# A change to a kernel

A Trainium2 kernel in Tile. Each change is traced through the code before it is run; then its result is given, and at the end why.

## The inputs

From the reference program:

~~~python
D_MODEL = 1024
BATCH = 1
SEQ = 512
DEPTH = 1
DN_HEADS = 8
DN_HEAD_DIM = 128
DN_DIM = DN_HEADS * DN_HEAD_DIM
DN_CHUNK = 64
CONV_WIDTH = 4
SGU_GROUPS = 8
SGU_GROUP_DIM = 128
SGU_DIM = SGU_GROUPS * SGU_GROUP_DIM
SGU_CHUNK = 128
N_GROUPS = 4
EXPERTS_PER_GROUP = 4
N_EXPERTS = N_GROUPS * EXPERTS_PER_GROUP
TOP_K_IN_GROUP = 2
EXPERT_FF = 256
DEEPNORM_ALPHA = (2.0 * DEPTH) ** 0.25
DEEPNORM_BETA = (8.0 * DEPTH) ** -0.25
LN_EPS = 1e-5
NORM_EPS = 1e-6
PROJ_SIZES = (3 * DN_DIM, DN_DIM, DN_HEADS, DN_HEADS, 2 * SGU_DIM, D_MODEL, D_MODEL)
PROJ_DIM = sum(PROJ_SIZES)
kernel_name = "hybrid_deltanet_sgu_hmoe_deepnorm"
_drawn_inputs = setup_inputs
def setup_inputs(seed: int = 0) -> dict:
    key = jax.random.key(seed)
    ks = jax.random.split(key, 24)
    f32 = jnp.float32
    nrm = lambda k, shape, scale: jax.random.normal(k, shape, f32) * scale
    dt = jnp.exp(jax.random.uniform(ks[4], (DEPTH, DN_HEADS), f32,
                                    minval=float(np.log(1e-3)), maxval=float(np.log(1e-1))))
    return {
        "x": nrm(ks[0], (BATCH, SEQ, D_MODEL), 1.0),
        "w_in": nrm(ks[1], (DEPTH, D_MODEL, PROJ_DIM), D_MODEL ** -0.5),
        "conv_w": nrm(ks[2], (DEPTH, CONV_WIDTH, 3 * DN_DIM), CONV_WIDTH ** -0.5),
        "a_log": jnp.log(jax.random.uniform(ks[3], (DEPTH, DN_HEADS), f32, minval=1.0, maxval=16.0)),
        "dt_bias": dt + jnp.log(-jnp.expm1(-dt)),
        "dn_norm_g": 1.0 + nrm(ks[5], (DEPTH, DN_HEAD_DIM), 0.1),
        "w_dn_out": nrm(ks[6], (DEPTH, DN_DIM, D_MODEL), DN_DIM ** -0.5),
        "sgu_ln_g": 1.0 + nrm(ks[7], (DEPTH, SGU_DIM), 0.1),
        "sgu_ln_b": nrm(ks[8], (DEPTH, SGU_DIM), 0.02),
        "spatial_w": nrm(ks[9], (DEPTH, SGU_GROUPS, SGU_CHUNK, SGU_CHUNK), 0.05),
        "spatial_b": 1.0 + nrm(ks[10], (DEPTH, SGU_GROUPS, SGU_CHUNK), 0.1),
        "w_sgu_out": nrm(ks[11], (DEPTH, SGU_DIM, D_MODEL), SGU_DIM ** -0.5),
        "w_out": nrm(ks[12], (DEPTH, D_MODEL, D_MODEL), D_MODEL ** -0.5 * DEEPNORM_BETA),
        "ln1_g": 1.0 + nrm(ks[13], (DEPTH, D_MODEL), 0.1),
        "ln1_b": nrm(ks[14], (DEPTH, D_MODEL), 0.02),
        "router_group_w": nrm(ks[15], (DEPTH, D_MODEL, N_GROUPS), D_MODEL ** -0.5),
        "router_group_b": nrm(ks[16], (DEPTH, N_GROUPS), 0.01),
        "router_expert_w": nrm(ks[17], (DEPTH, D_MODEL, N_EXPERTS), D_MODEL ** -0.5),
        "router_expert_b": nrm(ks[18], (DEPTH, N_EXPERTS), 0.01),
        "expert_w_gate": nrm(ks[19], (DEPTH, N_EXPERTS, D_MODEL, EXPERT_FF), D_MODEL ** -0.5),
        "expert_w_up": nrm(ks[20], (DEPTH, N_EXPERTS, D_MODEL, EXPERT_FF), D_MODEL ** -0.5),
        "expert_w_down": nrm(ks[21], (DEPTH, N_EXPERTS, EXPERT_FF, D_MODEL), EXPERT_FF ** -0.5 * DEEPNORM_BETA),
        "ln2_g": 1.0 + nrm(ks[22], (DEPTH, D_MODEL), 0.1),
        "ln2_b": nrm(ks[23], (DEPTH, D_MODEL), 0.02),
    }
def setup_inputs(seed=0):
    import zlib
    import numpy as np
    out = dict(_drawn_inputs(seed))
    spreads = {}
    factors = {'dn_norm_g': 2.798,
     'sgu_ln_g': 5.025,
     'sgu_ln_b': 45.889,
     'spatial_b': 2.847,
     'router_group_b': 26.886,
     'router_expert_b': 29.559,
     'ln2_b': 2.925}
    for name, (base, spread) in spreads.items():
        noise = np.random.default_rng([zlib.crc32(name.encode()), seed]).standard_normal(out[name].shape)
        drawn = base * np.exp(spread * noise) if base else spread * noise
        out[name] = __import__('jax').numpy.asarray(drawn.astype(out[name].dtype))
    for name, factor in factors.items():
        out[name] = (out[name] * factor).astype(out[name].dtype)
    return out
~~~

## The kernel

This version passes the check below. Parts that the changes do not touch are left out, as marked.

~~~python
import math
from contextlib import ExitStack
import numpy as np
import concourse.bass as bass
import concourse.tile as tile
from concourse import mybir
from concourse._compat import with_exitstack
F32 = mybir.dt.float32
F32R = mybir.dt.float32r
F16 = mybir.dt.float16
BF16 = mybir.dt.bfloat16
I32 = mybir.dt.int32
AF = mybir.ActivationFunctionType
ALU = mybir.AluOpType
AX = mybir.AxisListType
D = 1024
S = 512
NT = 4
H = 8
KT = 8
NE = 16
FF = 256
ALPHA = 2.0 ** 0.25
LN_EPS = 1e-5
NORM_EPS = 1e-6
NEG = -1e30
CAP = 128
# ... lines 28 to 30 left out
def body(ctx: ExitStack, tc: tile.TileContext, P: dict, out, dbg=None):
    nc = tc.nc
    dbg = dbg or {}
    V, A, G, T, SP = nc.vector, nc.scalar, nc.gpsimd, nc.tensor, nc.sync
    psA = ctx.enter_context(tc.tile_pool(name="psA", bufs=4, space=bass.MemoryType.PSUM))
    psB = ctx.enter_context(tc.tile_pool(name="psB", bufs=4, space=bass.MemoryType.PSUM))
    dram = ctx.enter_context(tc.tile_pool(name="dram", bufs=1, space=bass.MemoryType.DRAM))
    AKB = 196
# ... lines 39 to 42 left out
    base = -(-first // 32) * 32
    uid = [0]
    def place(off, n, dt, parts=128):
# ... lines 46 to 52 left out
    def reg(kb, *shape, dt=F32):
        n = int(np.prod(shape))
        o = int(round(kb * 256))
        assert o + n <= n_all, (kb, shape)
        return shaped(place(o, n, dt), shape)
    def regr(kb, *shape):
        return reg(kb, *shape, dt=F32R)
    def both(kb, *shape):
        return reg(kb, *shape), regr(kb, *shape)
    f_ = lambda ap: ap.bitcast(F32)
    def pa():
        t = psA.tile([128, 512], F32, name="pa")
        return t
    def pb():
        t = psB.tile([128, 512], F32, name="pb")
        return t
    def v3(ap, b=128):
        return ap.rearrange("p (a b) -> p a b", b=b)
    coff = [AKB * 256]
    def carve(off, shape, dt, parts=128):
        half = dt in (F16, BF16)
        n = int(np.prod(shape))
        w = (n + 1) // 2 if half else n
        assert off + w <= n_all, (off, shape)
        return shaped(place(off, n, dt, parts), shape), off + -(-w // 8) * 8
    def cst(*shape, dt=F32, parts=128):
        ap, coff[0] = carve(coff[0], shape, dt, parts)
        return ap
    def temps(kb, limit_kb):
        o = [int(kb * 256)]
        def get(*shape, dt=F32, parts=128):
            ap, o[0] = carve(o[0], shape, dt, parts)
            assert o[0] <= limit_kb * 256, (kb, o)
            return ap
        return get
    et = temps(168, 184)
    jp = et(128, dt=I32)
    G.iota(jp, pattern=[[1, 128]], base=0, channel_multiplier=-1)
    ident = cst(128)
    V.tensor_scalar(ident, jp, 0.0, None, op0=ALU.is_equal)
    def bcast(src_ap, n):
        return bass.AP(tensor=src_ap.tensor, offset=src_ap.offset, ap=[[0, 128], [1, n]])
# ... lines 95 to 105 left out
    WRAW = [32, 40, 48]
    WHI = [56, 64]
# ... lines 108 to 110 left out
    def split(raw, lo, hi, eng="v"):
        A.activation(hi, raw, AF.Copy)
        sub(eng, lo, raw, hi)
    def wload(src, eng="v"):
        i = wcnt[0]
        wcnt[0] += 1
        raw, lo = both(WRAW[i % 3], KT, 256)
        hi = regr(WHI[i % 2], KT, 256)
# ... lines 119 to 135 left out
    V.tensor_scalar(upper, jp, 0.0, None, op0=ALU.is_ge)
# ... lines 137 to 139 left out
    V.tensor_scalar(mask_i, jp, 0.0, NEG, op0=ALU.is_lt, op1=ALU.mult)
# ... lines 141 to 150 left out
    def mm3(o, lh, ll, rh, rl, first, last):
        T.matmul(o, lh, rh, start=first, stop=False)
        T.matmul(o, lh, rl, start=False, stop=False)
        T.matmul(o, ll, rh, start=False, stop=last)
# ... lines 155 to 162 left out
    def tok_tile(w, i, lh=None, ll=None):
        whi, wlo = w
        p = pa()
        ts = slice(i * 128, (i + 1) * 128)
# ... lines 167 to 173 left out
    for k in range(KT):
        mm3(p[:16], wabh[:, k, :], wabl[:, k, :], XHI[:, k, :], XLO[:, k, :], k == 0, k == KT - 1)
    abT = et(S, parts=16)
    A.activation(abT, p[:16], AF.Copy)
    p = pb()
    pab = p[:, :64].rearrange("p (c a) -> p a c", a=16)
    for i in range(NT):
        T.transpose(p[:, i * 16:(i + 1) * 16], abT[:, i * 128:(i + 1) * 128], ident[:16, :16])
    B8 = lambda ap: ap[:, :, None].to_broadcast([128, H, NT])
    beta = cst(*HC)
    A.activation(beta, pab[:, 8:16], AF.Sigmoid)
    sx, se, su, sl = (et(*HC) for _ in range(4))
    V.tensor_tensor(sx, pab[:, 0:8], B8(dtb), ALU.add)
    A.activation(se, sx, AF.Abs)
    A.activation(se, se, AF.Exp, scale=-1.0)
    V.tensor_scalar(su, se, 1.0, None, op0=ALU.add)
# ... lines 190 to 192 left out
    V.tensor_scalar(su, su, 1.0, None, op0=ALU.subtract)
    V.tensor_tensor(su, se, su, ALU.subtract)
    V.tensor_tensor(sl, sl, su, ALU.add)
    V.scalar_tensor_tensor(sl, sx, 0.0, sl, op0=ALU.max, op1=ALU.add)
# ... lines 197 to 200 left out
    p = pb()
# ... lines 202 to 206 left out
    ngc, nG, Gc, GL, kd = (cst(*HC) for _ in range(5))
# ... lines 208 to 211 left out
    V.tensor_tensor(kd, gl, gc, ALU.subtract)
    A.activation(kd, kd, AF.Exp)
    p = pb()
    T.transpose(p[:32, :128], gc.rearrange("p a b -> p (a b)"), ident)
    gcT = et(128, parts=32)
    V.tensor_copy(gcT, p[:32, :128])
    gcd = dram.tile([32, 128], F32, name="gcd")
    SP.dma_start(gcd, gcT)
    QK = reg(136, NT, H, 128)
    DM = QK
    for c in range(NT):
        src = bass.AP(tensor=gcd.tensor, offset=gcd.offset + c * 128, ap=[[0, 128], [NT * 128, H], [1, 128]])
        SP.dma_start(DM[:, c], src)
        G.tensor_tensor(DM[:, c], DM[:, c], mask_i[:, None, :].to_broadcast([128, 8, 128]), ALU.add)
    for c in range(NT):
        for h in range(H):
            A.activation(DM[:, c, h], DM[:, c, h], AF.Exp, bias=ngc[:, h, c:c + 1])
    KTr = reg(72, H, S)
    QTr = reg(88, H, S)
    VT = reg(104, NT, H, 128)
    AT = reg(120, NT, H, 128)
    XM = reg(152, NT, H, 128)
    YM = reg(168, NT, H, 128)
    CONV = [192, 194]
    ccnt = [0]
    def scratch(*shape):
        ccnt[0] += 1
        return reg(CONV[ccnt[0] % 2], *shape)
    def conv_silu(p, n, dst):
        acc = scratch(S)
        wc = lambda j: colT[:, j * 24 + n:j * 24 + n + 1]
        A.activation(acc, p, AF.Copy, scale=wc(3))
        for s in (1, 2, 3):
            V.scalar_tensor_tensor(acc[:, s:], p[:, :S - s], wc(3 - s), acc[:, s:], op0=ALU.mult, op1=ALU.add)
        A.activation(dst, acc, AF.Silu)
    ssk = cst(*HC)
# ... lines 248 to 253 stand in the diff
        for j in range(2):
            h = cch * 2 + j
            p = chan_tile(w, j)
            conv_silu(p, 8 + h, KTr[:, h])
            p = pb()
            for c in range(NT):
                kc = KTr[:, h, c * 128:(c + 1) * 128]
                T.matmul(p[:, c * 128:(c + 1) * 128], kc, kc, start=True, stop=True)
            for c in range(NT):
                V.scalar_tensor_tensor(dscr, p[:, c * 128:(c + 1) * 128], 1.0, ident, op0=ALU.mult, op1=ALU.mult,
# ... lines 264 to 270 left out
    ADt = reg(164, 32, 32)
    PRD = reg(160, 1024)
    XD = reg(184, 32, 32)
    XDT = reg(188, 32, 32)
    dA = dram.tile([4, 32, 32, 32], F32, name="dA")
    dX = dram.tile([4, 32, 32, 32], F32, name="dX")
    dY = dram.tile([4, 32, 32, 32], F32, name="dY")
# ... lines 278 to 280 left out
    for j in range(4):
        ps_ = slice(32 * j, 32 * j + 32)
        SP.dma_start(dA[j].rearrange("u s t -> s u t"), ATu[ps_, :, ps_])
        SP.dma_start(ADt[ps_], dA[j])
        G.memset(ATu[ps_, :, ps_], 0.0)
    for c in range(2):
        G.memset(XM[:, c], 0.0)
    G.memset(YM, 0.0)
# ... lines 289 to 291 left out
    def inv_step(t):
        prd = PRD[:, :t * t].rearrange("p (s j) -> p s j", j=t)
        V.tensor_tensor(prd, XD[:, :t, :t], ADt[:, :t, t:t + 1].to_broadcast([128, t, t]), ALU.mult)
        V.tensor_reduce(XD[:, t, :t], prd.rearrange("p s j -> p j s"), axis=AX.X, op=ALU.add, negate=True)
# ... lines 296 to 298 left out
    for c in range(2, NT):
        G.memset(XM[:, c], 0.0)
    for j in range(4):
        ps_ = slice(32 * j, 32 * j + 32)
        SP.dma_start(dX[j], XD[ps_])
        SP.dma_start(XMu[ps_, :, ps_], dX[j].rearrange("u t s -> t u s"))
        SP.dma_start(dY[j], XDT[ps_])
        SP.dma_start(YMu[ps_, :, ps_], dY[j].rearrange("u s t -> s u t"))
    rs, rsi = cst(*HC), cst(*HC)
# ... lines 308 to 311 left out
    V.tensor_scalar(rs, rs, 0.5, None, op0=ALU.mult)
    for cch in range(4):
        w = wload(wcol("q", cch), "g")
        for j in range(2):
            h = cch * 2 + j
            p = chan_tile(w, j)
            conv_silu(p, h, QTr[:, h])
            p = pb()
            for c in range(NT):
                T.transpose(p[:, c * 128:(c + 1) * 128], QTr[:, h, c * 128:(c + 1) * 128], ident)
            for c in range(NT):
                A.activation(dsc2, p[:, c * 128:(c + 1) * 128], AF.Square, accum_out=ssq[:, h, c:c + 1])
            p = pb()
# ... lines 325 to 328 left out
    for cch in range(4):
# ... lines 330 to 344 left out
    for c in range(NT):
        for hh in range(2):
            hs = slice(hh * 4, hh * 4 + 4)
# ... lines 348 to 354 left out
            A.activation(qm, v3(p), AF.Copy)
            src = ym
            for it in range(3):
                p = pb()
                for u in range(4):
                    T.matmul(p[:, u * 128:(u + 1) * 128], qm[:, u], src[:, u], start=True, stop=True)
                dst = at if it == 2 else zm
                V.tensor_tensor(dst, ym, v3(p), ALU.subtract)
                src = dst
    SS = reg(184, H, 128)
    QS = reg(188, H, 128)
    KD = reg(192, H, 128)
    B128 = lambda ap: ap[:, :, None].to_broadcast([128, 4, 128])
    for c in range(NT):
        cs = slice(c * 128, (c + 1) * 128)
        if c < NT - 1:
            for hh in range(2):
                hs = slice(hh * 4, hh * 4 + 4)
                p = pb()
                for u in range(4):
                    T.transpose(p[:, u * 128:(u + 1) * 128], KTr[:, hh * 4 + u, cs], ident)
                V.tensor_tensor(KD[:, hs], v3(p), B128(kd[:, hs, c]), ALU.mult)
        for hh in range(2):
            hs = slice(hh * 4, hh * 4 + 4)
            if c > 0:
                p = pb()
                for u in range(4):
                    T.matmul(p[:, u * 128:(u + 1) * 128], KTr[:, hh * 4 + u, cs], SS[:, hh * 4 + u], start=True, stop=True)
                for u in range(4):
                    h = hh * 4 + u
                    V.scalar_tensor_tensor(VT[:, c, h], p[:, u * 128:(u + 1) * 128], nG[:, h, c:c + 1], VT[:, c, h],
                                           op0=ALU.mult, op1=ALU.add)
                p = pb()
                for u in range(4):
                    T.matmul(p[:, u * 128:(u + 1) * 128], QTr[:, hh * 4 + u, cs], SS[:, hh * 4 + u], start=True, stop=True)
                for u in range(4):
                    h = hh * 4 + u
                    A.activation(QS[:, h], p[:, u * 128:(u + 1) * 128], AF.Copy, scale=Gc[:, h, c:c + 1])
            p = pb()
            for u in range(4):
                T.matmul(p[:, u * 128:(u + 1) * 128], AT[:, c, hh * 4 + u], VT[:, c, hh * 4 + u], start=True, stop=True)
            V.tensor_tensor(VT[:, c, hs], v3(p), B128(fk[:, hs, c]), ALU.mult)
            if c < NT - 1:
                p = pb()
                for u in range(4):
                    T.matmul(p[:, u * 128:(u + 1) * 128], KD[:, hh * 4 + u], VT[:, c, hh * 4 + u], start=True, stop=True)
                if c == 0:
                    V.tensor_copy(SS[:, hs], v3(p))
                else:
                    for u in range(4):
                        h = hh * 4 + u
                        V.scalar_tensor_tensor(SS[:, h], SS[:, h], GL[:, h, c:c + 1], p[:, u * 128:(u + 1) * 128],
                                               op0=ALU.mult, op1=ALU.add)
            p = pb()
            for u in range(4):
                T.matmul(p[:, u * 128:(u + 1) * 128], QK[:, c, hh * 4 + u], VT[:, c, hh * 4 + u], start=True, stop=True)
            if c > 0:
                V.tensor_tensor(QK[:, c, hs], v3(p), QS[:, hs], ALU.add)
            else:
                A.activation(QK[:, c, hs], v3(p), AF.Copy)
    Z = reg(152, NT, D)
    for cch in range(4):
        w = wload(wcol("z", cch))
        for i in range(NT):
            p = tok_tile(w, i)
            zc = Z[:, i, cch * 256:(cch + 1) * 256]
            A.activation(zc, p, AF.Silu)
            G.tensor_tensor(v3(zc), v3(zc), ng_b[:, None, :].to_broadcast([128, 2, 128]), ALU.mult)
    magic = cst(1, dt=I32)
    G.iota(magic, pattern=[[0, 1]], base=0x5f3759df, channel_multiplier=0)
    def rsqrt(y, t, a):
        n = t.shape[1]
# ... lines 427 to 433 stand in the diff
    OHI = regr(72, NT, H, 128)
    OLO = regr(88, NT, H, 128)
    ms, ory, ort = cst(NT, H), cst(NT, H), cst(NT, H)
    for c in range(NT):
        for h in range(H):
            A.activation(dsc2, QK[:, c, h], AF.Square, accum_out=ms[:, c, h:h + 1])
        V.scalar_tensor_tensor(ms[:, c], ms[:, c], 1.0 / 128.0, mq[:, :, c], op0=ALU.mult, op1=ALU.add)
        rsqrt(ory[:, c], ms[:, c], ort[:, c])
        for h in range(H):
            V.scalar_tensor_tensor(QK[:, c, h], QK[:, c, h], ory[:, c, h:h + 1], Z[:, c, h * 128:(h + 1) * 128],
                                   op0=ALU.mult, op1=ALU.mult)
        for hh in range(2):
            hs = slice(hh * 4, hh * 4 + 4)
            p = pb()
            for u in range(4):
                T.transpose(p[:, u * 128:(u + 1) * 128], QK[:, c, hh * 4 + u], ident)
            A.activation(OHI[:, c, hs], v3(p), AF.Copy)
            V.tensor_tensor(OLO[:, c, hs], v3(p), f_(OHI[:, c, hs]), ALU.subtract)
    UG = [both(168 + 2 * gi, S) for gi in range(8)]
    for cch in range(4):
        w = wload(wcol("u", cch))
        for j in range(2):
            p = chan_tile(w, j)
            A.activation(UG[cch * 2 + j][0], p, AF.Gelu)
    VS = reg(104, NT, D)
    for cch in range(4):
        w = wload(wcol("vs", cch))
        for i in range(NT):
            p = tok_tile(w, i)
            A.activation(VS[:, i, cch * 256:(cch + 1) * 256], p, AF.Gelu)
    WSR = reg(120, 8, 128)
    WST = reg(124, 8, 128)
    EG = reg(128, 8, 128)
    SP.dma_start(WSR, P["spatial_w"][0].rearrange("g t s -> t g s"))
    G.affine_select(out=WSR, in_=WSR, compare_op=ALU.is_ge, fill=0.0, base=0, pattern=[[0, 8], [-1, 128]],
                    channel_multiplier=1)
    for hh in range(2):
        p = pb()
        for u in range(4):
            T.transpose(p[:, u * 128:(u + 1) * 128], WSR[:, hh * 4 + u], ident)
        A.activation(WST[:, hh * 4:hh * 4 + 4], v3(p), AF.Copy)
    SP.dma_start(EG.rearrange("p a b -> p (a b)"), bcast(P["spatial_b"][0], 1024))
    for hh in range(2):
        p = pb()
        T.matmul(p, ones, WST[:, hh * 4:hh * 4 + 4], start=True, stop=True)
        for u in range(4):
# ... lines 480 to 503 stand in the diff
    for gi in range(8):
        p = pb()
        for i in range(NT):
            T.matmul(p[:, i * 128:(i + 1) * 128], VS[:, i, gi * 128:(gi + 1) * 128], WST[:, gi], start=True, stop=True)
        s_ = SG[gi % 2]
        V.scalar_tensor_tensor(s_, v3(p), colT[:, 96 + gi:97 + gi], EG[:, gi, None, :].to_broadcast([128, 4, 128]),
                               op0=ALU.mult, op1=ALU.add)
        u_, gl_ = UG[gi]
        G.tensor_tensor(u_, u_, s_.rearrange("p a b -> p (a b)"), ALU.mult)
        A.activation(GHI[:, gi], u_, AF.Copy)
        V.tensor_tensor(gl_, u_, f_(GHI[:, gi]), ALU.subtract)
    YHI = regr(104, 8, S)
    YLO = regr(152, 8, S)
    SIG = [reg(184, S), reg(186, S)]
    YT = [reg(188, S), reg(190, S)]
    HT = reg(120, NT, D)
    for i in range(NT):
        SP.dma_start(HT[:, i, :], x_in[:, i, :])
    for cch in range(4):
        cols = slice(cch * 256, (cch + 1) * 256)
        w1 = wload(wcol("gdn", cch))
# ... lines 525 to 527 left out
        w2 = wload(P["w_dn_out"][0][:, cols])
# ... lines 529 to 531 left out
        w3 = wload(wcol("gsgu", cch))
        for j in range(2):
            p = chan_tile(w3, j)
            A.activation(SIG[j], p, AF.Sigmoid)
        w4 = wload(P["w_sgu_out"][0][:, cols])
        for j in range(2):
            n = cch * 2 + j
            p = chan_tile(w4, j, lambda k: GHI[:, k], lambda k: UG[k][1])
            V.tensor_tensor(SIG[j], p, SIG[j], ALU.mult)
# ... lines 541 to 575 stand in the diff
    SP.dma_start(rb[:, 0:4], bcast(P["router_group_b"][0], 4))
    SP.dma_start(rb[:, 4:20], bcast(P["router_expert_b"][0], 16))
    wrs = cst(2, 20)
    wrg = cst(KT, 20)
    V.tensor_tensor(wrg, wr, colT[:, 120:128, None].to_broadcast([128, KT, 20]), ALU.mult)
    V.tensor_reduce(wrs[:, 1], wrg.rearrange("p k n -> p n k"), axis=AX.X, op=ALU.add)
    V.tensor_tensor(wrg, wr, colT[:, 112:120, None].to_broadcast([128, KT, 20]), ALU.mult)
    V.tensor_reduce(wrs[:, 0], wrg.rearrange("p k n -> p n k"), axis=AX.X, op=ALU.add)
    p = pb()
    T.matmul(p[:, 0:40], ones, wrs, start=True, stop=True)
    gsb = cst(2, 20)
    V.tensor_copy(gsb[:, 0], p[:, 0:20])
    V.tensor_tensor(gsb[:, 1], p[:, 20:40], rb, ALU.add)
    wo = P["w_out"][0]
    def out_tile(w, cch, i):
# ... lines 591 to 609 stand in the diff
            p = pb()
            for u in range(2):
                k = cch * 2 + u
                T.transpose(p[:, u * 128:(u + 1) * 128], HT[:, i, k * 128:(k + 1) * 128], ident)
            A.activation(PT[cch], v3(p[:, 0:256]), AF.Copy)
            for u in range(2):
                k = cch * 2 + u
                T.matmul(plg[:20, :128], wrg[:, k, :], PT[cch][:, u], start=k == 0, stop=k == KT - 1)
# ... lines 618 to 632 stand in the diff
    for i in range(NT):
        if i >= 2:
# ... lines 635 to 641 stand in the diff
    V.tensor_scalar(upper_s, jp2, 0.0, None, op0=ALU.is_gt)
    ones_b = rt(128, dt=BF16)
    V.memset(ones_b, 1.0)
    io = rt(16, dt=I32)
    G.iota(io, pattern=[[1, 16]], base=0, channel_multiplier=0)
    iof = rt(16)
# ... lines 648 to 658 stand in the diff
        b4 = lambda ap: ap[:, :, :, None].to_broadcast([128, NT, n, 4])
        V.tensor_reduce(m, src, axis=AX.X, op=ALU.max)
        V.tensor_tensor(tmp, src, b4(m), ALU.is_equal)
        V.tensor_tensor(tmp, tmp, dsc[:, None, None, :].to_broadcast([128, NT, n, 4]), ALU.mult)
        V.tensor_reduce(tm, tmp, axis=AX.X, op=ALU.max)
        V.tensor_tensor(oh, tmp, b4(tm), ALU.is_equal)
        return m, oh
    lge = lg[:, :, 4:20].rearrange("p i (g j) -> p i g j", j=4)
    m1, oh1 = first_max(lge, 4)
    lg2 = rt(NT, 4, 4)
# ... lines 669 to 673 left out
    EO = rt(NT, 2, 16)
    for n, o_ in enumerate((oh1, oh2)):
        V.tensor_tensor(EO[:, :, n].rearrange("p i (g j) -> p i g j", j=4), o_,
                        goh4[:, :, :, None].to_broadcast([128, NT, 4, 4]), ALU.mult)
    EA = rt(NT, 16, dt=BF16)
    V.tensor_tensor(EA, EO[:, :, 0], EO[:, :, 1], ALU.add)
    pc = pb()
    T.matmul(pc[:, 0:64], upper_s, EA, start=True, stop=False)
    for i in range(NT - 1):
        T.matmul(pc[:, (i + 1) * 16:64], ones_b, EA[:, i, None, :].to_broadcast([128, NT - 1 - i, 16]), start=False,
                 stop=i == NT - 2)
    rk2, eid = rt(NT, 2), rt(NT, 2)
    s32 = rt(NT, 2, 16)
# ... lines 687 to 702 stand in the diff
    cmx = rt(1)
# ... lines 704 to 713 stand in the diff
    ml, e2, t1 = rt(NT, 2), rt(NT), rt(NT)
    V.tensor_reduce(ml, mm, axis=AX.X, op=ALU.add)
    V.tensor_tensor(e2, ml[:, :, 1], ml[:, :, 0], ALU.subtract)
    A.activation(e2, e2, AF.Exp)
# ... lines 718 to 765 stand in the diff
            SP.dma_start(OGU[:, :, FF:512], P["expert_w_up"][0][bass.ds(e, 1)].rearrange("o (k p) f -> p (o k) f", p=128))
            SP.dma_start(OD, P["expert_w_down"][0][bass.ds(e, 1)].rearrange("o (k p) d -> p (o k) d", p=128))
            for b in range(1, NBLK):
                oi = ot(1, dt=I32)
                SP.dma_start(oi, iD[bass.ds(e * (NBLK - 1) + (b - 1), 1)].rearrange("b p o -> p (b o)"))
                G.indirect_dma_start(out=OX, out_offset=None, in_=hD,
                                     in_offset=bass.IndirectOffsetOnAxis(ap=oi[:, 0:1], axis=0))
                for hh in range(2):
                    p = pb()
                    for u in range(4):
                        k = hh * 4 + u
                        T.transpose(p[:, u * 128:(u + 1) * 128], OX[:, k * 128:(k + 1) * 128], ident)
                    V.tensor_copy(OXT[:, hh * 4:hh * 4 + 4], v3(p))
                p = pa()
                for k in range(KT):
                    T.matmul(p, OXT[:, k], OGU[:, k], start=k == 0, stop=k == KT - 1)
                A.activation(OS, p[:, 0:FF], AF.Silu)
                V.tensor_tensor(OS, OS, p[:, FF:512], ALU.mult)
# ... lines 784 to 795 stand in the diff
        V.tensor_scalar(oslf, rk2, float(-CAP), 0.0, op0=ALU.add, op1=ALU.max)
        V.scalar_tensor_tensor(oslf, eid, float((NBLK - 1) * CAP), oslf, op0=ALU.mult, op1=ALU.add)
        V.tensor_copy(osl, oslf)
        for i in range(NT):
            for n in range(2):
# ... lines 801 to 875 stand in the diff
        "router_expert_b", "expert_w_gate", "expert_w_up", "expert_w_down", "ln2_g", "ln2_b"]
def kernel(**inputs):
    import concourse.bacc as bacc
    from concourse.bass_utils import run_bass_kernel_spmd
    nc = bacc.Bacc("TRN2", target_bir_lowering=False, num_devices=1)
    arrays, params = {}, {}
    for name in _INS:
        a = np.ascontiguousarray(inputs[name])
        arrays[f"in_{name}_dram"] = a
        params[name] = nc.dram_tensor(f"in_{name}_dram", a.shape, mybir.dt.from_np(a.dtype), kind="ExternalInput").ap()
    out = nc.dram_tensor("out_0_dram", (1, S, D), F32, kind="ExternalOutput").ap()
# ... lines 887 to 890 left out
~~~

## The check

Each version is built for the chip and then run in the instruction-level simulator with its race detector on. The run must end, and the outputs must be finite and agree with the reference within bounds. A version can fail by a data race, a semaphore race, a deadlock, NaN or inf, wrong values, a read of memory that it has not written, or a refusal by the build. The simulator fills memory that was never written with NaN and refuses most reads of bytes that still belong to an earlier tile. Tile gives a tile its slot at its first write; tiles of one tag take their slots in the order in which the code first writes them, while other ready work may be reordered; a deadlock over slots is found when the kernel is built.

## Change 1, to the kernel above

~~~diff
--- before.py
+++ after.py
@@ -248,6 +248,7 @@
     ssq = cst(*HC)
     fk = cst(*HC)
     fr = cst(*HC)
+    spare = coff[0]
     dscr, dsc2 = cst(128), cst(128)
     for cch in range(4):
         w = wload(wcol("k", cch), "g")
@@ -427,7 +428,7 @@
         yi, ti = y.bitcast(I32), t.bitcast(I32)
         V.tensor_scalar(yi, ti, 1, None, op0=ALU.logical_shift_right)
         V.tensor_tensor(yi, magic.to_broadcast([128, n]), yi, ALU.subtract)
-        for _ in range(4):
+        for _ in range(3):
             V.tensor_tensor(a, y, y, ALU.mult)
             V.scalar_tensor_tensor(a, a, -0.5, t, op0=ALU.mult, op1=ALU.mult)
             V.scalar_tensor_tensor(y, a, 1.5, y, op0=ALU.add, op1=ALU.mult)
@@ -480,24 +481,27 @@
             gi = hh * 4 + u
             V.scalar_tensor_tensor(EG[:, gi], p[:, u * 128:(u + 1) * 128], colT[:, 104 + gi:105 + gi], EG[:, gi],
                                    op0=ALU.mult, op1=ALU.add)
-    st, mv = cst(NT, 2, 6), cst(NT, 2)
+    st, mv = cst(NT, 4, 6), cst(NT, 2)
     lnt, rst, lna, nmr = (cst(NT) for _ in range(4))
-    def ln_stats(ap, i):
-        for hh in range(2):
-            V.bn_stats(st[:, i, hh], ap[:, hh * 512:(hh + 1) * 512])
-        V.bn_aggr(mv[:, i], st[:, i])
+    def ln_part(ap, i, n, parts):
+        w = D // parts
+        V.bn_stats(st[:, i, n], ap[:, n * w:(n + 1) * w])
+    def ln_stats(i, parts, eps=LN_EPS):
+        V.bn_aggr(mv[:, i], st[:, i, 0:parts])
         c = slice(i, i + 1)
-        V.tensor_scalar(lnt[:, c], mv[:, i, 1:2], LN_EPS, None, op0=ALU.add)
+        V.tensor_scalar(lnt[:, c], mv[:, i, 1:2], eps, None, op0=ALU.add)
         yi = rst.bitcast(I32)
         V.tensor_scalar(yi[:, c], lnt.bitcast(I32)[:, c], 1, None, op0=ALU.logical_shift_right)
         V.tensor_tensor(yi[:, c], magic, yi[:, c], ALU.subtract)
         V.tensor_scalar(lnt[:, c], lnt[:, c], -0.5, None, op0=ALU.mult)
-        for _ in range(4):
+        for _ in range(3):
             V.tensor_scalar(lna[:, c], rst[:, c], rst[:, c], lnt[:, c], op0=ALU.mult, op1=ALU.mult)
             V.tensor_scalar(rst[:, c], lna[:, c], 1.5, rst[:, c], op0=ALU.add, op1=ALU.mult)
         V.scalar_tensor_tensor(nmr[:, c], mv[:, i, 0:1], -1.0, rst[:, c], op0=ALU.mult, op1=ALU.mult)
     for i in range(NT):
-        ln_stats(VS[:, i], i)
+        ln_part(VS[:, i], i, 0, 2)
+        ln_part(VS[:, i], i, 1, 2)
+        ln_stats(i, 2)
         V.tensor_scalar(VS[:, i], VS[:, i], rst[:, i:i + 1], nmr[:, i:i + 1], op0=ALU.mult, op1=ALU.add)
     GHI = regr(136, 8, S)
     SG = [reg(184, 4, 128), reg(186, 4, 128)]
@@ -541,35 +545,45 @@
             G.tensor_tensor(YT[j], YT[j], SIG[j], ALU.add)
             A.activation(YHI[:, n], YT[j], AF.Copy)
             V.tensor_tensor(YLO[:, n], YT[j], f_(YHI[:, n]), ALU.subtract)
-    GR_RAW = [0, 8, 16, 24, 72, 80, 88, 96, 136, 144, 168, 176, 104]
+    GR_RAW = [0, 8, 16, 24, 72, 80, 88, 96, 136, 144, 168, 176, 104, 112, 160]
     GR_HI = [32, 40, 48, 56, 64]
-    ecnt = [0]
-    ew = {}
-    def eload(e, parts=(0, 1, 2)):
-        if e >= NE:
+    order = []
+    for e in range(NE + 1):
+        if e < NE:
+            order += [(e, 0), (e, 1)]
+        if e > 0:
+            order.append((e - 1, 2))
+    raws, ready = {}, {}
+    def eload(n):
+        if n >= len(order):
             return
-        out_ = ew.setdefault(e, [])
-        for part in parts:
-            n = ecnt[0]
-            ecnt[0] += 1
-            kb = GR_RAW[n % len(GR_RAW)]
-            if part < 2:
-                raw, lo = both(kb, 4, 512)
-                ks = slice(part * 512, part * 512 + 512)
-                SP.dma_start(raw[:, :, 0:FF], P["expert_w_gate"][0][e][ks].rearrange("(k p) f -> p k f", p=128))
-                SP.dma_start(raw[:, :, FF:512], P["expert_w_up"][0][e][ks].rearrange("(k p) f -> p k f", p=128))
-                hi = regr(GR_HI[n % len(GR_HI)], 4, 512)
-            else:
-                raw, lo = both(kb, 2, D)
-                SP.dma_start(raw, P["expert_w_down"][0][e].rearrange("(k p) d -> p k d", p=128))
-                hi = regr(GR_HI[n % len(GR_HI)], 2, D)
-            out_.append((raw, lo, hi))
+        e, part = order[n]
+        kb = GR_RAW[n % len(GR_RAW)]
+        if part < 2:
+            raw, lo = both(kb, 4, 512)
+            ks = slice(part * 512, part * 512 + 512)
+            SP.dma_start(raw[:, :, 0:FF], P["expert_w_gate"][0][e][ks].rearrange("(k p) f -> p k f", p=128))
+            SP.dma_start(raw[:, :, FF:512], P["expert_w_up"][0][e][ks].rearrange("(k p) f -> p k f", p=128))
+        else:
+            raw, lo = both(kb, 2, D)
+            SP.dma_start(raw, P["expert_w_down"][0][e].rearrange("(k p) d -> p k d", p=128))
+        raws[order[n]] = raw, lo
+    def esplit(n):
+        if n >= len(order):
+            return
+        e, part = order[n]
+        raw, lo = raws[order[n]]
+        kb = GR_HI[n % len(GR_HI)]
+        hi = regr(kb, 4, 512) if part < 2 else regr(kb, 2, D)
+        for s in ((slice(0, 2), slice(2, 4)) if part < 2 else (slice(0, 1), slice(1, 2))):
+            split(raw[:, s], lo[:, s], hi[:, s], "v" if part < 2 else "g")
+        ready[order[n]] = hi, lo
     LNR = reg(184, 2, D)
     def ln_rows(gname, bname, dst):
         SP.dma_start(dst[:, 0], bcast(P[gname][0], D))
         SP.dma_start(dst[:, 1], bcast(P[bname][0], D))
     ln_rows("ln1_g", "ln1_b", LNR)
-    wr = cst(KT, 20)
+    wr = reg(192, KT, 20)
     SP.dma_start(wr[:, :, 0:4], P["router_group_w"][0].rearrange("(k p) n -> p k n", p=128))
     SP.dma_start(wr[:, :, 4:20], P["router_expert_w"][0].rearrange("(k p) n -> p k n", p=128))
     rb = cst(20)
@@ -591,19 +605,27 @@
         p = tok_tile(w, i, YHI, YLO)
         hc = HT[:, i, cch * 256:(cch + 1) * 256]
         V.scalar_tensor_tensor(hc, hc, ALPHA, p, op0=ALU.mult, op1=ALU.add)
+        ln_part(HT[:, i], i, cch, 4)
     for cch in (0, 1):
         w = wload(wo[:, cch * 256:(cch + 1) * 256])
         for i in range(NT):
             out_tile(w, cch, i)
     w2 = wload(wo[:, 512:768])
     w3 = wload(wo[:, 768:1024])
-    for e in range(4):
-        eload(e)
+    for n in range(len(GR_RAW)):
+        eload(n)
     hD = dram.tile([S, D], F32, name="hD")
     lg = cst(NT, 20)
-    lgT = cst(128, parts=20)
+    lgT = carve(spare, (128,), F32, 20)[0]
     lgb = cst(20)
     PT = [reg(192 + n, 2, 128) for n in range(4)]
+    def normalize(i, gb):
+        a, b = HT[:, i, 0:640], HT[:, i, 640:1024]
+        A.activation(b, b, AF.Identity, scale=rst[:, i:i + 1], bias=nmr[:, i:i + 1])
+        G.tensor_tensor(b, b, gb[:, 0, 640:1024], ALU.mult)
+        G.tensor_tensor(b, b, gb[:, 1, 640:1024], ALU.add)
+        V.scalar_tensor_tensor(a, a, mv[:, i, 0:1], gb[:, 0, 0:640], op0=ALU.subtract, op1=ALU.mult)
+        V.scalar_tensor_tensor(a, a, rst[:, i:i + 1], gb[:, 1, 0:640], op0=ALU.mult, op1=ALU.add)
     def finish(i):
         plg = pb()
         for cch in range(4):
@@ -618,15 +640,10 @@
         A.activation(lgT, plg[:20, :128], AF.Copy)
         p = pb()
         T.transpose(p[:, :20], lgT, ident[:20, :20])
-        ln_stats(HT[:, i], i)
+        ln_stats(i, 4)
         V.scalar_tensor_tensor(lgb, gsb[:, 0], nmr[:, i:i + 1], gsb[:, 1], op0=ALU.mult, op1=ALU.add)
         V.scalar_tensor_tensor(lg[:, i], p[:, :20], rst[:, i:i + 1], lgb, op0=ALU.mult, op1=ALU.add)
-        a, b = HT[:, i, 0:640], HT[:, i, 640:1024]
-        A.activation(b, b, AF.Identity, scale=rst[:, i:i + 1], bias=nmr[:, i:i + 1])
-        G.tensor_tensor(b, b, LNR[:, 0, 640:1024], ALU.mult)
-        G.tensor_tensor(b, b, LNR[:, 1, 640:1024], ALU.add)
-        V.scalar_tensor_tensor(a, a, mv[:, i, 0:1], LNR[:, 0, 0:640], op0=ALU.subtract, op1=ALU.mult)
-        V.scalar_tensor_tensor(a, a, rst[:, i:i + 1], LNR[:, 1, 0:640], op0=ALU.mult, op1=ALU.add)
+        normalize(i, LNR)
         SP.dma_start(hD[i * 128:(i + 1) * 128], HT[:, i])
     out_tile(w2, 2, 0)
     out_tile(w2, 2, 1)
@@ -635,7 +652,7 @@
             out_tile(w2, 2, i)
         out_tile(w3, 3, i)
         finish(i)
-    rt = temps(152, 168)
+    rt = temps(60, 72)
     jp2 = rt(128, dt=I32)
     G.iota(jp2, pattern=[[1, 128]], base=0, channel_multiplier=-1)
     upper_s = rt(128, dt=BF16)
@@ -648,11 +665,13 @@
     V.tensor_copy(iof, io)
     dsc = rt(4)
     V.tensor_scalar(dsc, iof[:, 0:4], -1.0, 4.0, op0=ALU.mult, op1=ALU.add)
-    ir = rt(128)
+    ir = carve(spare + 128, (128,), F32)[0]
     G.iota(ir, pattern=[[1, 128]], base=0, channel_multiplier=0, allow_small_or_imprecise_dtypes=True)
-    tid = rt(NT)
-    G.iota(tid, pattern=[[128, NT]], base=0, channel_multiplier=1, allow_small_or_imprecise_dtypes=True)
-    gt, sli, idx = cst(NT, 2), cst(NT, 2, dt=I32), cst(16, dt=I32)
+    pid = rt(1)
+    G.iota(pid, pattern=[[0, 1]], base=0, channel_multiplier=1, allow_small_or_imprecise_dtypes=True)
+    NL = 14
+    sli, idx, gsl = cst(NT, 2, dt=I32), cst(16, dt=I32), cst(16)
+    rke = cst(NE - NL, NT)
     def first_max(src, n):
         m, tm = rt(NT, n), rt(NT, n)
         tmp, oh = rt(NT, n, 4), rt(NT, n, 4)
@@ -687,16 +706,25 @@
     V.tensor_tensor(s32, EO, pc[:, 0:64].rearrange("p (i o e) -> p i o e", o=1, e=16).to_broadcast([128, NT, 2, 16]),
                     ALU.mult)
     V.tensor_reduce(rk2, s32, axis=AX.X, op=ALU.add)
-    TE = rt(NT, 2, 16, dt=F16)
-    V.tensor_tensor(TE, EO, tid[:, :, None, None].to_broadcast([128, NT, 2, 16]), ALU.mult)
-    RO = rt(NT, 2, 128, dt=F16)
-    V.tensor_tensor(RO, ir[:, None, None, :].to_broadcast([128, NT, 2, 128]),
-                    rk2[:, :, :, None].to_broadcast([128, NT, 2, 128]), ALU.is_equal)
-    p = pb()
+    TE = rt(NT, 2, 2, 16, dt=BF16)
     for i in range(NT):
-        for n in range(2):
-            T.matmul(p[:, 0:16], RO[:, i, n], TE[:, i, n], start=i + n == 0, stop=i == NT - 1 and n == 1)
-    V.tensor_copy(idx, p[:, 0:16])
+        V.tensor_scalar(TE[:, i, :, 0], EO[:, i], 128.0 * i, None, op0=ALU.mult)
+    V.tensor_scalar(TE[:, :, :, 1], EO, pid, None, op0=ALU.mult)
+    RO = rt(NT, 2, 128, dt=BF16)
+    def rank_one_hot(rk):
+        for i in range(0, NT, 2):
+            V.tensor_tensor(RO[:, i:i + 2], ir[:, None, None, :].to_broadcast([128, 2, 2, 128]),
+                            rk[:, i:i + 2, :, None].to_broadcast([128, 2, 2, 128]), ALU.is_equal)
+    def rank_tokens(dst):
+        p = pb()
+        for i in range(NT):
+            for n in range(2):
+                for m in range(2):
+                    T.matmul(p[:, 0:16], RO[:, i, n], TE[:, i, n, m], start=i + n + m == 0,
+                             stop=i == NT - 1 and n + m == 2)
+        V.tensor_copy(dst, p[:, 0:16])
+    rank_one_hot(rk2)
+    rank_tokens(idx)
     p = pb()
     for i in range(NT):
         T.matmul(p[:, 0:16], ones_b, EA[:, i], start=i == 0, stop=i == NT - 1)
@@ -704,10 +732,19 @@
     V.tensor_reduce(cmx, p[:, 0:16], axis=AX.X, op=ALU.max)
     cmi = cst(1, dt=I32)
     V.tensor_copy(cmi, cmx)
+    XG = [reg(184, D), reg(188, D)]
+    def gather(e):
+        if e < NE:
+            G.indirect_dma_start(out=XG[e % 2], out_offset=None, in_=hD,
+                                 in_offset=bass.IndirectOffsetOnAxis(ap=idx[:, e:e + 1], axis=0))
+    gather(0)
+    gather(1)
+    gt = rt(NT, 2)
     ge, pg = rt(NT, 4), rt(NT)
     V.tensor_tensor(ge, lg[:, :, 0:4], gm.to_broadcast([128, NT, 4]), ALU.subtract)
     A.activation(ge, ge, AF.Exp)
     V.tensor_reduce(pg, ge, axis=AX.X, op=ALU.add)
+    V.tensor_scalar(pg, pg, ALPHA, None, op0=ALU.mult)
     mm = rt(NT, 2, 4)
     V.tensor_tensor(mm[:, :, 0], m1, goh4, ALU.mult)
     V.tensor_tensor(mm[:, :, 1], m2, goh4, ALU.mult)
@@ -718,48 +755,50 @@
     V.scalar_tensor_tensor(t1, e2, 1.0, pg, op0=ALU.add, op1=ALU.mult)
     V.reciprocal(gt[:, :, 0], t1)
     V.tensor_tensor(gt[:, :, 1], gt[:, :, 0], e2, ALU.mult)
+    GE, GB = rt(NT, 2, 16), rt(NT, 2, 3, 16, dt=BF16)
+    V.tensor_tensor(GE, EO, gt[:, :, :, None].to_broadcast([128, NT, 2, 16]), ALU.mult)
+    for n in range(3):
+        V.tensor_copy(GB[:, :, :, n], GE)
+        if n < 2:
+            V.tensor_tensor(GE, GE, GB[:, :, :, n], ALU.subtract)
+    p = pb()
+    for i in range(NT):
+        for n in range(2):
+            T.matmul(p[:, 0:48], RO[:, i, n], GB[:, i, n].rearrange("p a b -> p (a b)"),
+                     start=i + n == 0, stop=i == NT - 1 and n == 1)
+    V.tensor_copy(gsl, p[:, 0:16])
+    V.tensor_tensor(gsl, gsl, p[:, 16:32], ALU.add)
+    V.tensor_tensor(gsl, gsl, p[:, 32:48], ALU.add)
+    ZROW = NL * CAP
     V.tensor_tensor(s32, EO, iof[:, None, None, :].to_broadcast([128, NT, 2, 16]), ALU.mult)
     V.tensor_reduce(eid, s32, axis=AX.X, op=ALU.add)
     slf, ovr = rt(NT, 2), rt(NT, 2)
-    V.tensor_scalar(slf, rk2, float(CAP - 1), None, op0=ALU.min)
-    V.scalar_tensor_tensor(slf, eid, float(CAP), slf, op0=ALU.mult, op1=ALU.add)
     V.tensor_scalar(ovr, rk2, float(CAP), None, op0=ALU.is_ge)
-    gto, gtf = rt(NT, 2), rt(NT, 2)
-    V.tensor_tensor(gto, gt, ovr, ALU.mult)
-    V.tensor_tensor(gtf, gt, gto, ALU.subtract)
-    lo1 = rt(NT)
-    slo = rt(NT, 2)
-    V.tensor_tensor(lo1, slf[:, :, 0], slf[:, :, 1], ALU.is_lt)
-    V.tensor_tensor(slo[:, :, 0], slf[:, :, 0], slf[:, :, 1], ALU.min)
-    V.tensor_tensor(slo[:, :, 1], slf[:, :, 0], slf[:, :, 1], ALU.max)
-    V.tensor_copy(sli, slo)
-    hi1, gsw = rt(NT), rt(NT, 2, 2)
-    V.tensor_scalar(hi1, lo1, -1.0, 1.0, op0=ALU.mult, op1=ALU.add)
-    V.tensor_tensor(gsw[:, :, 0], gtf, lo1[:, :, None].to_broadcast([128, NT, 2]), ALU.mult)
-    V.tensor_tensor(gsw[:, :, 1], gtf, hi1[:, :, None].to_broadcast([128, NT, 2]), ALU.mult)
-    V.tensor_tensor(gt[:, :, 0], gsw[:, :, 0, 0], gsw[:, :, 1, 1], ALU.add)
-    V.tensor_tensor(gt[:, :, 1], gsw[:, :, 0, 1], gsw[:, :, 1, 0], ALU.add)
-    for i in range(NT):
-        G.tensor_scalar(HT[:, i], HT[:, i], ALPHA, None, op0=ALU.mult)
+    V.scalar_tensor_tensor(slf, eid, float(CAP), rk2, op0=ALU.mult, op1=ALU.add)
+    V.scalar_tensor_tensor(slf, ovr, float(ZROW), slf, op0=ALU.mult, op1=ALU.add)
+    V.tensor_scalar(sli, slf, float(ZROW), None, op0=ALU.min)
+    for e in range(NL, NE):
+        r = rke[:, e - NL]
+        V.tensor_tensor(ovr, rk2, EO[:, :, :, e], ALU.mult)
+        V.tensor_reduce(r, ovr, axis=AX.X, op=ALU.add)
+        V.tensor_tensor(r, r, EA[:, :, e], ALU.add)
+        V.tensor_scalar(r, r, 1.0, None, op0=ALU.subtract)
     yO = dram.tile([(NBLK - 1) * NE * CAP, D], F32, name="yO")
     iD = dram.tile([NE * (NBLK - 1), CAP, 1], I32, name="iD")
     most = nc.values_load(cmi[0:1, 0:1], min_val=0, max_val=S,
                           skip_runtime_bounds_check_because="a count of tokens")
     with tc.If(most > CAP):
-        ot = temps(120 - 8, 120)
-        OGU, OD, OX, OXT = reg(32, KT, 512), reg(48, 2, D), reg(184, D), reg(188, KT, 128)
-        OY, OS, OFT = reg(56, D), reg(60, FF), reg(61, 2, 128)
+        ot = temps(193.5, 196)
+        OGU, OD, OX, OXT = reg(32, KT, 512), reg(48, 2, D), reg(56, D), reg(152, KT, 128)
+        OY, OS, OFT = reg(156, D), reg(192, FF), reg(193, FF)
         oidx = ot(NBLK - 1, 16, dt=I32)
-        ork = ot(NT, 2)
+        ork, gto = ot(NT, 2), ot(NT, 2)
+        V.tensor_scalar(gto, rk2, float(CAP), None, op0=ALU.is_ge)
+        V.tensor_tensor(gto, gt, gto, ALU.mult)
         for b in range(1, NBLK):
             V.tensor_scalar(ork, rk2, float(CAP * b), None, op0=ALU.subtract)
-            V.tensor_tensor(RO, ir[:, None, None, :].to_broadcast([128, NT, 2, 128]),
-                            ork[:, :, :, None].to_broadcast([128, NT, 2, 128]), ALU.is_equal)
-            p = pb()
-            for i in range(NT):
-                for n in range(2):
-                    T.matmul(p[:, 0:16], RO[:, i, n], TE[:, i, n], start=i + n == 0, stop=i == NT - 1 and n == 1)
-            V.tensor_copy(oidx[:, b - 1], p[:, 0:16])
+            rank_one_hot(ork)
+            rank_tokens(oidx[:, b - 1])
             SP.dma_start(iD.rearrange("(e b) p o -> p b (e o)", b=NBLK - 1)[:, b - 1], oidx[:, b - 1])
         with tc.For_i(0, NE, 1) as e:
             SP.dma_start(OGU[:, :, 0:FF], P["expert_w_gate"][0][bass.ds(e, 1)].rearrange("o (k p) f -> p (o k) f", p=128))
@@ -784,12 +823,12 @@
                 p = pb()
                 for f in range(2):
                     T.transpose(p[:, f * 128:(f + 1) * 128], OS[:, f * 128:(f + 1) * 128], ident)
-                V.tensor_copy(OFT, v3(p[:, 0:256]))
+                V.tensor_copy(OFT, p[:, 0:256])
                 for n in range(2):
                     p = pa()
                     ns = slice(n * 512, (n + 1) * 512)
                     for f in range(2):
-                        T.matmul(p, OFT[:, f], OD[:, f, ns], start=f == 0, stop=f == 1)
+                        T.matmul(p, OFT[:, f * 128:(f + 1) * 128], OD[:, f, ns], start=f == 0, stop=f == 1)
                     V.tensor_copy(OY[:, ns], p)
                 SP.dma_start(yO[bass.ds(e * ((NBLK - 1) * CAP) + (b - 1) * CAP, CAP)], OY)
         osl, oslf = ot(NT, 2, dt=I32), ot(NT, 2)
@@ -801,75 +840,114 @@
                 G.indirect_dma_start(out=OX, out_offset=None, in_=yO,
                                      in_offset=bass.IndirectOffsetOnAxis(ap=osl[:, i, n:n + 1], axis=0))
                 V.scalar_tensor_tensor(HT[:, i], OX, gto[:, i, n:n + 1], HT[:, i], op0=ALU.mult, op1=ALU.add)
-    XG = [reg(184, D), reg(188, D)]
-    XGH = [regr(152, KT, 128), regr(156, KT, 128)]
-    XGL = [regr(160, KT, 128), regr(164, KT, 128)]
-    YO = [reg(112, D), reg(116, D)]
-    SGB = [reg(192, FF), reg(193, FF)]
-    FHH = [regr(194, 2, 128), regr(195, 2, 128)]
-    FHL = [cst(2, 128, dt=F32R), cst(2, 128, dt=F32R)]
-    yD = dram.tile([NE * CAP, D], F32, name="yD")
-    def gather(e):
-        G.indirect_dma_start(out=XG[e % 2], out_offset=None, in_=hD,
-                             in_offset=bass.IndirectOffsetOnAxis(ap=idx[:, e:e + 1], axis=0))
-    def expert(e):
-        (r0, l0, h0), (r1, l1, h1), (r2, l2, h2) = ew[e]
-        split(r0, l0, h0, "v")
-        split(r1, l1, h1, "v")
-        split(r2, l2, h2, "g")
-        xg, xh, xl = XG[e % 2], XGH[e % 2], XGL[e % 2]
-        gather(e)
-        for hh in range(2):
-            p = pb()
-            for u in range(4):
-                k = hh * 4 + u
-                T.transpose(p[:, u * 128:(u + 1) * 128], xg[:, k * 128:(k + 1) * 128], ident)
-            hs = slice(hh * 4, hh * 4 + 4)
-            A.activation(xh[:, hs], v3(p), AF.Copy)
-            V.tensor_tensor(xl[:, hs], v3(p), f_(xh[:, hs]), ALU.subtract)
-        eload(e + 4, (0,))
-        p = pa()
-        for k in range(KT):
-            wh, wl = ((h0, l0), (h1, l1))[k // 4]
-            mm3(p, xh[:, k], xl[:, k], wh[:, k % 4], wl[:, k % 4], k == 0, k == KT - 1)
-        eload(e + 4, (1, 2))
-        sgb = SGB[e % 2]
-        A.activation(sgb, p[:, 0:FF], AF.Silu)
-        V.tensor_tensor(sgb, sgb, p[:, FF:512], ALU.mult)
+    XGH, XGL = regr(152, KT, 128), regr(156, KT, 128)
+    YO = reg(192, D)
+    SGB, FHH, FHL = cst(FF), cst(2, 128, dt=F32R), cst(2, 128, dt=F32R)
+    yD = dram.tile([ZROW + 1, D], F32, name="yD")
+    Y_LAST = [(regr(136, D), regr(140, D)), (regr(144, D), regr(148, D))]
+    OHT = [regr(168, S), regr(170, S)]
+    ROL = reg(172, 128)
+    used = [0]
+    def stream():
+        n = used[0]
+        used[0] += 1
+        eload(n + len(GR_RAW))
+        esplit(n + len(GR_HI))
+    def turn(e, hh):
+        if e >= NE:
+            return
+        p = pb()
+        for u in range(4):
+            k = hh * 4 + u
+            T.transpose(p[:, u * 128:(u + 1) * 128], XG[e % 2][:, k * 128:(k + 1) * 128], ident)
+        hs = slice(hh * 4, hh * 4 + 4)
+        A.activation(XGH[:, hs], v3(p), AF.Copy)
+        V.tensor_tensor(XGL[:, hs], v3(p), f_(XGH[:, hs]), ALU.subtract)
+    pgu = {}
+    def gate_up(e, part):
+        if e >= NE:
+            return
+        if part == 0:
+            pgu[e] = pa()
+        wh, wl = ready[(e, part)]
+        for k in range(4):
+            kk = part * 4 + k
+            mm3(pgu[e], XGH[:, kk], XGL[:, kk], wh[:, k], wl[:, k], kk == 0, kk == KT - 1)
+        stream()
+    for n in range(len(GR_HI)):
+        esplit(n)
+    turn(0, 0)
+    turn(0, 1)
+    gather(2)
+    gate_up(0, 0)
+    turn(1, 0)
+    gate_up(0, 1)
+    turn(1, 1)
+    gather(3)
+    V.memset(YO[0:1], 0.0)
+    SP.dma_start(yD[ZROW:ZROW + 1], YO[0:1])
+    for e in range(NE):
+        p = pgu[e]
+        A.activation(SGB, p[:, 0:FF], AF.Silu)
+        V.tensor_tensor(SGB, SGB, p[:, FF:512], ALU.mult)
+        gate_up(e + 1, 0)
         p = pb()
         for f in range(2):
-            T.transpose(p[:, f * 128:(f + 1) * 128], sgb[:, f * 128:(f + 1) * 128], ident)
-        fh, fl = FHH[e % 2], FHL[e % 2]
-        A.activation(fh, v3(p[:, 0:256]), AF.Copy)
-        V.tensor_tensor(fl, v3(p[:, 0:256]), f_(fh), ALU.subtract)
-        yo = YO[e % 2]
+            T.transpose(p[:, f * 128:(f + 1) * 128], SGB[:, f * 128:(f + 1) * 128], ident)
+        A.activation(FHH, v3(p[:, 0:256]), AF.Copy)
+        V.tensor_tensor(FHL, v3(p[:, 0:256]), f_(FHH), ALU.subtract)
+        turn(e + 2, 0)
+        gate_up(e + 1, 1)
+        turn(e + 2, 1)
+        if e + 4 < NE:
+            gather(e + 4)
+        wh, wl = ready[(e, 2)]
         for n in range(2):
             p = pa()
             ns = slice(n * 512, (n + 1) * 512)
             for f in range(2):
-                mm3(p, fh[:, f], fl[:, f], h2[:, f, ns], l2[:, f, ns], f == 0, f == 1)
-            A.activation(yo[:, ns], p, AF.Copy)
-        SP.dma_start(yD[e * CAP:(e + 1) * CAP], yo)
-    for e in range(NE):
-        expert(e)
-    LNR2 = reg(72, 2, D)
-    ln_rows("ln2_g", "ln2_b", LNR2)
+                mm3(p, FHH[:, f], FHL[:, f], wh[:, f, ns], wl[:, f, ns], f == 0, f == 1)
+            w_ = gsl[:, e:e + 1]
+            if e < NL:
+                A.activation(YO[:, ns], p, AF.Copy, scale=w_)
+            else:
+                yh, yl = Y_LAST[e - NL]
+                A.activation(yh[:, ns], p, AF.Copy, scale=w_)
+                V.scalar_tensor_tensor(yl[:, ns], p, w_, f_(yh[:, ns]), op0=ALU.mult, op1=ALU.subtract)
+        stream()
+        if e < NL:
+            SP.dma_start(yD[e * CAP:(e + 1) * CAP], YO)
+        if e == NL - 2:
+            for m in range(NE - NL):
+                p = pb()
+                for i in range(NT):
+                    V.tensor_scalar(ROL, ir, rke[:, m, i:i + 1], None, op0=ALU.is_equal)
+                    T.transpose(p[:, i * 128:(i + 1) * 128], ROL, ident)
+                A.activation(OHT[m], p, AF.Copy)
+            LNR2 = reg(24, 2, D)
+            ln_rows("ln2_g", "ln2_b", LNR2)
+        if e == NL - 1:
+            YG = [[reg(o + 4 * n, D) for n in range(2)] for o in (72, 80, 88, 96)]
+            for i in range(NT):
+                for n in range(2):
+                    G.indirect_dma_start(out=YG[i][n], out_offset=None, in_=yD,
+                                         in_offset=bass.IndirectOffsetOnAxis(ap=sli[:, i, n:n + 1], axis=0))
+                G.tensor_tensor(YG[i][0], YG[i][0], YG[i][1], ALU.add)
+                V.tensor_tensor(HT[:, i], HT[:, i], YG[i][0], ALU.add)
     out_v = out.rearrange("b (i p) d -> p (b i) d", p=128)
-    YG = [[reg(o + 4 * n, D) for n in range(2)] for o in (0, 8, 16, 24)]
-    rows_of = (yD[0:(NE - 1) * CAP], yD)
-    for n in range(2):
-        for i in range(NT):
-            G.indirect_dma_start(out=YG[i][n], out_offset=None, in_=rows_of[n],
-                                 in_offset=bass.IndirectOffsetOnAxis(ap=sli[:, i, n:n + 1], axis=0))
-            V.scalar_tensor_tensor(HT[:, i], YG[i][n], gt[:, i, n:n + 1], HT[:, i], op0=ALU.mult, op1=ALU.add)
     for i in range(NT):
-        ln_stats(HT[:, i], i)
-        a, b = HT[:, i, 0:640], HT[:, i, 640:1024]
-        A.activation(b, b, AF.Identity, scale=rst[:, i:i + 1], bias=nmr[:, i:i + 1])
-        G.tensor_tensor(b, b, LNR2[:, 0, 640:1024], ALU.mult)
-        G.tensor_tensor(b, b, LNR2[:, 1, 640:1024], ALU.add)
-        V.scalar_tensor_tensor(a, a, mv[:, i, 0:1], LNR2[:, 0, 0:640], op0=ALU.subtract, op1=ALU.mult)
-        V.scalar_tensor_tensor(a, a, rst[:, i:i + 1], LNR2[:, 1, 0:640], op0=ALU.mult, op1=ALU.add)
+        ts = slice(i * 128, (i + 1) * 128)
+        for n in range(2):
+            ns = slice(n * 512, (n + 1) * 512)
+            p = pa() if i % 2 else pb()
+            for m in range(NE - NL):
+                yh, yl = Y_LAST[m]
+                T.matmul(p, OHT[m][:, ts], yh[:, ns], start=m == 0, stop=False)
+                T.matmul(p, OHT[m][:, ts], yl[:, ns], start=False, stop=m == NE - NL - 1)
+            V.tensor_tensor(HT[:, i, ns], HT[:, i, ns], p, ALU.add)
+            ln_part(HT[:, i], i, n, 2)
+        ln_stats(i, 2, LN_EPS / ALPHA ** 2)
+        normalize(i, LNR2)
         SP.dma_start(out_v[:, i], HT[:, i])
 _INS = ["x", "w_in", "conv_w", "a_log", "dt_bias", "dn_norm_g", "w_dn_out", "sgu_ln_g", "sgu_ln_b", "spatial_w",
         "spatial_b", "w_sgu_out", "w_out", "ln1_g", "ln1_b", "router_group_w", "router_group_b", "router_expert_w",
~~~

### Trace

1. The hunks in order.
 - Allocation: `spare = coff[0]` records the offset of `dscr`; `dsc2` follows at `spare + 128`.
 - `rsqrt`: 4 Newton trips become 3.
 - `ln_stats`: split into `ln_part` (one `bn_stats`) and an aggregate; `st` grows to (NT, 4, 6).
 - Expert loading: `GR_RAW` goes from 13 to 15 slots, adding 112 and 160. A list `order` replaces the counter; `eload(n)` is the DMA, `esplit(n)` makes hi and lo. `wr` moves to `reg(192, KT, 20)`.
 - Output projection: `ln_part` is called in `out_tile`. The preload goes from 12 loads to `len(GR_RAW)`. `lgT` moves to `spare`; `normalize` is factored out.
 - Router: `rt` moves from 152–168 to 60–72, `ir` to `spare + 128`; TE and RO become BF16; `gsl` and `rke` are new.
 - Overflow branch: regions move; `ot` is at 193.5–196 and `OFT` at 193.
 - Experts: software pipeline, gates applied at evacuation, a zero row in `yD`, the last two experts by one-hot matmul, final layernorm with `LN_EPS / ALPHA ** 2`.

2. `spare`. `dscr` serves the k phase, and the last printed use of `dsc2` is in the `ms` loop. `lgT` (20 partitions, 128 words) and `ir` (128 words) come later in the program and fit exactly over the two 128-word buffers. Closed by `dscr, dsc2 = cst(128), cst(128)`.

3. Newton steps. The 0x5f3759df start has a relative error of about 1.8e-3 after one step, 5e-6 after two and near fp32 rounding after three. No loss.

4. Layernorm statistics. `out_tile` calls `ln_part(HT[:, i], i, cch, 4)` on 256 columns, right after those columns are written. `finish(i)` follows `out_tile(w3, 3, i)`, so all four parts exist before `ln_stats(i, 4)`. Equal counts aggregate properly. Closed.

5. `wr` at 192. It has 8·20 = 160 words, 192 to 192.625 KB, and overlaps `PT[0]` at 192–193. Both readers of `wr` are the two `V.tensor_tensor(wrg, wr, ...)` lines, before `finish` first writes `PT`. `finish` multiplies by `wrg`, not `wr`. Closed.

6. The preload. Question: are all 15 raw slots free when `for n in range(len(GR_RAW)): eload(n)` stands in the program? A slot of 4·512 words is 8 KB. Live at that line:
 - `YHI = regr(104, 8, S)`: 4096 words, 104–120 KB.
 - `YLO = regr(152, 8, S)`: 152–168 KB.
 - `HT` at 120–136; `LNR` at 184–192.
 - the weights `w2` and `w3` in 32–72.
 Slots 0–24, 72–96, 136, 144, 168 and 176 cover buffers whose last printed uses are over (`XHI`, `XLO`, `OHI`, `OLO`, `GHI`, `UG`). The old loop, `for e in range(4): eload(e)`, took n = 0..11 and stopped just before index 12, which is 104.
 The new loop goes on:
 - n = 12, `order[12] = (4, 1)`, kb = 104: DMA over 104–112, which is `YHI` k = 0..3.
 - n = 13, `order[13] = (3, 2)`, kb = 112: DMA over 112–120, which is `YHI` k = 4..7.
 - n = 14, `order[14] = (5, 0)`, kb = 160: DMA over 160–168, which is `YLO` k = 4..7.
 Who still reads `YHI` and `YLO`? `p = tok_tile(w, i, YHI, YLO)` in `out_tile`. Calls for cch 0 and 1 stand above the loop, but `out_tile(w2, 2, 0)`, `out_tile(w2, 2, 1)` and, in the `for i in range(NT)` loop, `out_tile(w2, 2, i)` and `out_tile(w3, 3, i)` stand below it. All eight calls for columns 512–1023 come after the overwrite in program order.

7. What kind of failure is this? `place` is left out, but the kernel reuses one region under many names (`raw, lo = both(...)`), so the dependencies must follow bytes for the version above to pass. On that reading the DMA waits for the cch 0 and 1 matmuls, and the later matmuls wait for the DMA: ordered, so no race. The bytes have been written, so no NaN and no unwritten read. The matmul then multiplies w_out by expert weights in place of the mixed activations. These are random numbers of scale 1/32 (gate, up) or about 1/16 times beta (down), so half of each `HT` row loses its mixer contribution. The first layernorm, the router logits and `hD` all follow from it. The result is finite and wrong.

8. Could the order be saved by reordering? The scheduler may move ready work, but the RAW edge from DMA to matmul points the wrong way for the intended value; it fixes the wrong data on every schedule. The finding stands.

9. `rt` at 60–72. It overlaps the hi buffers of `w2`/`w3` (56–72), whose last reads are in the loop above it, and `GR_HI` 56 and 64. The first `esplit` follows the router and the If. Values needed later (`sli`, `idx`, `gsl`, `rke`, `ir`) are outside `rt`. Closed.

10. Ranks and gates. TE splits the token into 128·i and the partition, both exact in bf16; `stop` falls on i = 3, n = 1, m = 1, the last matmul. GB takes three bf16 pieces of each gate, summed in `gsl`. `pg` times ALPHA divides both gates by ALPHA, matching an unscaled `HT` and eps over ALPHA squared. Closed.

11. Overflow branch. `OFT = reg(193, FF)` is words 49408–49664. `ot` starts at 193.5·256 = 49536, so `oidx`, `ork` and `gto` begin inside `OFT`. `gto` is written before `For_i` and read after it in `V.scalar_tensor_tensor(HT[:, i], OX, gto...)`; the loop's `V.tensor_copy(OFT, p[:, 0:256])` covers it, for instance at 49592–49600 if `NBLK` is 4 (that line is left out). If some expert has more than 128 tokens, the overflow gates are garbage. This is a second fault, dependent on the data.

12. Expert pipeline. Consumption in trip e is (e+1, 0), (e+1, 1), (e, 2), that is n = 3e+2, 3e+3, 3e+4, which matches `order`. `stream()` after use n reloads slot n+15 and splits n+5, whose raw load was issued earlier. Trip 0: n = 2, 3, 4; trip 7: 23, 24, 25; trip 15 only n = 47, the last of 48. `gather(e + 4)` follows both `turn(e + 2, ...)` calls on the same `XG`. Closed.

13. Tail. `LNR2` at 24 overlays slot 3, last used by n = 33 = (11, 1), consumed in trip 10. `YG` at 72–104 overlays n = 34..37, done by trip 12. `OHT` and `ROL` overlay slot 10, n = 40 = (12, 2), used just before the block in trip 12. `yD` has 1793 rows and `sli` is capped at 1792, whose row is zeroed. Closed.

14. Weighing. The preload over `YHI` and `YLO` is certain on every schedule and independent of routing; the `gto` overlap needs an expert above 128 tokens. Both give finite wrong numbers. The forecast is a run that ends, with outputs far from the reference because columns 512–1023 of the output projection were computed from expert weights.

Verdict before the run: it gives wrong values (chance of passing: 4 in 100).

### Result

The version read memory that it had not written, or went out of bounds.

~~~text
RuntimeError: Attempt to read data for sbuf tensor r211_3510 (id: 217) accessed memory that's potentially conflicting with
  - r308_4778 (line 47, id: 314)
~~~

## Trying a fix

Step 6 found it. Numbering `place` calls forward from `YHI`, the thirteenth preload's `raw` is 97 later, so r211_3510 is `YHI` and r308_4778 is `order[12]` at 104. Loads 12 to 14 must wait. Step 11's `OFT` overlap is the same slip.

~~~diff
--- before.py
+++ after.py
@@ -613,5 +613,5 @@
     w2 = wload(wo[:, 512:768])
     w3 = wload(wo[:, 768:1024])
-    for n in range(len(GR_RAW)):
+    for n in range(12):
         eload(n)
     hD = dram.tile([S, D], F32, name="hD")
@@ -653,4 +653,6 @@
         out_tile(w3, 3, i)
         finish(i)
+    for n in range(12, len(GR_RAW)):
+        eload(n)
     rt = temps(60, 72)
     jp2 = rt(128, dt=I32)
@@ -789,5 +791,5 @@
                           skip_runtime_bounds_check_because="a count of tokens")
     with tc.If(most > CAP):
-        ot = temps(193.5, 196)
+        ot = temps(194, 196)
         OGU, OD, OX, OXT = reg(32, KT, 512), reg(48, 2, D), reg(56, D), reg(152, KT, 128)
         OY, OS, OFT = reg(156, D), reg(192, FF), reg(193, FF)
~~~

Twelve preloads keep off 104 to 120 and 160 to 168; the other three follow the last `out_tile`, still before the first `esplit`. Nothing from the router to the experts uses those ranges. `ot` now starts where `OFT` ends, and its 512 words likely exceed what is carved by far. The risk is a second fault in the new expert pipeline or tail, whose slot arithmetic, recounted, comes out right. Chance of passing: 82 in 100.

The patched version passed the check.

The patch cures the fault: each value is read before it is replaced, and the run confirms the deferral (not run on a chip). Loads 12 to 14 no longer overlap the last `out_tile` calls. The `ot` hunk is right by the printed offsets, but no run tested it alone, and nothing shows that the branch ran. The count of 97 assumes that the left-out `place` numbers its calls one by one, and that the other left-out lines on the way call it no further.

## Why change 1 failed

The rule comes from the check's text and the message: the simulator refuses most reads through one tile's name of bytes that another tile has taken.

The kernel before the change loaded four experts, 12 parts, at this point. Slot 104 waited for `eload(e + 4, (0,))` inside `expert`, and neither 112 nor 160 was in the list.

For `ot` the rule is the same: a value that must outlive a loop, as `gto` must, may not share bytes with a buffer such as `OFT` that the loop writes.

A chip would be harmed (not run). In program order the DMA precedes the matmul: an enforced order feeds expert weights into the projection, and no order leaves a race, since the Trainium skill makes only a completion semaphore order a DMA.

The trace in hindsight. Step 6 found the overwrite correctly, slots and indices included. Step 7 went wrong: "The bytes have been written, so no NaN and no unwritten read." It treated "written" as sufficient and did not ask whose tile the bytes belonged to at the read. `reg` calls `place` for each load, so the added loads lie under names of their own over `YHI` and the upper half of `YLO`. The read is stopped before any wrong product reaches the output. Step 8, the forecast of finite wrong numbers in step 14 and the verdict inherit the slip.

Step 11's second fault recounts correctly: `OFT` ends at word 49664 and `ot` started at 49536. The patched version starts `ot` at 194 KB, which is word 49664, so the two no longer meet. The fault needed an expert above 128 tokens. The failing run stopped at another read, so the effect of this overlap was never shown.

To carry over. When a prefetch over hand-placed regions is lengthened, list the later reads of every buffer under each added slot; where a read through the old name remains, this check refuses most such reads and reports a foreign tile's bytes before any wrong value.
